# A change to a kernel

A Trainium2 kernel in raw Bass. Each change is traced through the code before it is run; then its result is given, and at the end why.

## The inputs

From the reference program:

~~~python
D_MODEL = 1024
BATCH = 1
SEQ = 256
DEPTH = 2
HEAD_DIM = 64
CHUNK = 64
FOX_HEADS = 4
FOX_BLOCK = 128
GLA_HEADS = 4
GLA_LOWRANK = 16
GLA_TAU = 16.0
RET_HEADS = 4
ROPE_THETA = 10000.0
SSD_HEADS = 8
SSD_GROUPS = 2
SSD_STATE = 64
SSD_CONV = 4
SSD_INNER = SSD_HEADS * HEAD_DIM
SSD_CONV_CH = SSD_INNER + 2 * SSD_GROUPS * SSD_STATE
FOX_W = FOX_HEADS * HEAD_DIM
GLA_W = GLA_HEADS * HEAD_DIM
RET_W = RET_HEADS * HEAD_DIM
N_BRANCH = 4
FFN_HIDDEN = ((8 * D_MODEL + 3 * 256 - 1) // (3 * 256)) * 256
NORM_EPS = 1e-6
IN_SPLITS = (FOX_W, FOX_W, FOX_W, FOX_HEADS,
             GLA_W, GLA_W, GLA_W, GLA_LOWRANK, GLA_W,
             RET_W, RET_W, RET_W, RET_W,
             SSD_INNER, SSD_CONV_CH, SSD_HEADS,
             N_BRANCH * D_MODEL)
N_IN = sum(IN_SPLITS)
GRID_W = 64
CTX_LEN = 256
N_MIXERS = 4
N_MOD = 9
D_FF = 2816
EPS = 1e-6
ROPE_BASE = 10000.0
ROPE_DIM = 64
Q_BLOCK = 128
NEG_INF = -1e30
MLA_HEADS = 8
MLA_Q_RANK = 512
MLA_KV_RANK = 256
NA_KH = 8
def setup_inputs(seed=0):
    out = dict(first_inputs(seed))
    for name, value in second_inputs(seed + 1).items():
        if name != "x":
            out[name + "_2"] = value
    return out
def setup_inputs(seed=0):
    import zlib
    import numpy as np
    out = dict(_drawn_inputs(seed))
    spreads = {}
    factors = {'ln2': 3.012,
     'fox_qn': 8.0,
     'fox_kn': 8.0,
     'gla_b': 2.96,
     'gla_norm': 5.442,
     'ret_norm': 6.031,
     'ssd_conv_b': 6.034,
     'ssd_norm': 3.913,
     'ctx_2': 3.469,
     'mod_b_2': 4.761,
     'norm_g_2': 8.0,
     'final_norm_g_2': 2.799,
     'mla_q_norm_2': 8.0,
     'mla_kv_norm_2': 8.0,
     'mla_w_uq_2': 3.53,
     'swa_sink_2': 8.0}
    for name, (base, spread) in spreads.items():
        noise = np.random.default_rng([zlib.crc32(name.encode()), seed]).standard_normal(out[name].shape)
        drawn = base * np.exp(spread * noise) if base else spread * noise
        out[name] = jnp.asarray(drawn.astype(out[name].dtype))
    for name, factor in factors.items():
        out[name] = (out[name] * factor).astype(out[name].dtype)
    return out
~~~

## The kernel

This version passes the check below. Parts that the changes do not touch are left out, as marked.

~~~python
from contextlib import ExitStack, contextmanager
import numpy as np
import concourse.bass as bass
from concourse import mybir
F32 = mybir.dt.float32
F32R = mybir.dt.float32r
I32 = mybir.dt.int32
ALU = mybir.AluOpType
ACT = mybir.ActivationFunctionType
AX_X = mybir.AxisListType.X
P = 128
D = 1024
KT = D // P
SEQ = 256
TT = SEQ // P
CTX = 256
BOTH = SEQ + CTX
DEPTH = 2
HD = 64
CHUNK = 64
# ... lines 21 to 31 left out
MLA_H = 8
# ... lines 33 to 36 left out
SLOTS = 4
# ... lines 38 to 41 left out
for _name, _n in (("la", 1), ("gkt", 6), ("gkv", 1), ("go", 2), ("gss", 1), ("rs", 4), ("ro", 1), ("rss", 2),
                  ("xt", 4), ("cb", 1), ("yo", 4), ("yss", 3), ("up", 2)):
    GATE_LOTS[_name] = range(_at, _at + _n)
    _at += _n
OPEN = {"proj": 3, "ffi": 3, "down": 3, "qkv": 3, "gate": 0, "wo": 1, "mlao": 1, "swao": 1}
# ... lines 47 to 53 stand in the diff
    _at += _w
N_CONST = _at
C1 = {"decay": (0, HEADS * CAUSAL), "reset": (HEADS * CAUSAL, HEADS * CAUSAL + SEQ)}
N_CONST1 = HEADS * CAUSAL + SEQ
PAR = {}
_at = 0
for _l in range(DEPTH):
    for _name, _w in (("ln1", KT), ("ln2", KT), ("fox_qn", 1), ("fox_kn", 1), ("gla_b", 2), ("gla_norm", 1),
                      ("ret_norm", 1), ("conv_w", XBC_T * CONV), ("conv_b", XBC_T), ("ssd_d", 4),
                      ("ssd_norm", 4), ("fox_bf", 1), ("dt_bias", 1), ("a_log", 1), ("gla_w2", 256)):
        PAR[_name, _l] = (_at, _at + _w)
        _at += _w
for _l in range(DEPTH):
    for _name, _w in (("mod_b", MOD_T), ("norm_g", 3 * KT)):
        PAR[_name, _l] = (_at, _at + _w)
        _at += _w
for _name, _w in (("final_g", KT), ("q_norm", 4), ("kv_norm", 2), ("sink", 16)):
# ... lines 71 to 78 left out
PROJ_ACT = dict([(f"x{i}", i) for i in range(6)] + [("gr0", 0), ("gr1", 1), ("rg0", 2), ("rg1", 3)] + [(f"z{i}", 4 + i) for i in range(4)])
PROJ_DVE = {"fq0": 0, "fq1": 1, "fk0": 2, "fk1": 3, "gq0": 4, "gq1": 5, "gk0": 6, "gk1": 7, "rqa": 8, "rqb": 9, "rka": 10, "rkb": 11}
PROJ_V = {"fv": 0, "gv": 1, "rv": 2}
def mod_positions():
    where, n = {}, 0
    def spread(tag, lots_, step):
        nonlocal n
        for k in range(step - 1, lots_, step):
            if n < DEPTH * MOD_T:
                where[tag, k] = n
                n += 1
    for l in range(DEPTH):
        spread(f"ffi{l}", 2 * FT, 4)
        spread(f"ffo{l}", 3 * KT, 6)
# ... lines 93 to 99 stand in the diff
    assert n == DEPTH * MOD_T
    return where
MOD_BEHIND = mod_positions()
def stage_table():
    order = []
    for l in range(DEPTH):
        order += [(f"proj{l}", len(PROJ_LOTS), 1), (f"gate{l}", 4 * KT, 1),
                  (f"up{l}", 10, 0), (f"wo{l}", KT, 1), (f"ffi{l}", 2 * FT, 1), (f"ffo{l}", 3 * KT, 1)]
# ... lines 108 to 114 stand in the diff
    raw, split, n = [], [], {}
    for tag, lots_, is_split in order:
        n[tag] = lots_
        for k in range(lots_):
            raw.append((tag, k))
# ... lines 120 to 127 left out
class Plan:
    def __init__(self, old=None):
        self.old = old
        self.count, self.event, self.alias, self.banks = {}, {}, {}, {}
        self.taken = set()
    def made(self, sem, key, inc=1):
        self.count[sem] = self.count.get(sem, 0) + inc
        assert (sem, key) not in self.event, (sem, key)
        self.event[sem, key] = self.count[sem]
    def value(self, sem, key):
        return 1 if self.old is None else self.old.event[sem, key]
def build(nc, old, x_in, ctx_in, pos_in, const_in, const1_in, par_in, w_proj, w_gate, w_up, w_out, ffn_in1, ffn_out1,
          mod_w, c_in, ffn_in2, ffn_out2, w_down, w_uq, w_ukv, w_mla_o, w_qkv, w_swa_o, out):
    plan = Plan(old)
    with ExitStack() as ctx:
# ... lines 143 to 147 left out
        def mark(name, key, inc=1):
            plan.made(name, key, inc)
            return sem(name), inc
        def done(name, key):
            if old is not None and (name, key) in old.alias:
                name, key = "free", old.alias[name, key]
            if name == "free":
                name = f"bank{bank_index.get(key, 0)}_free"
            return sem(name), plan.value(name, key)
# ... lines 157 to 163 left out
        def bank_free(key):
            b = ring["n"] % RING
            ring["n"] += 1
            plan.banks[key] = b
            name = f"bank{b}_free"
            before = plan.count.get(name, 0)
            plan.made(name, key)
            return sem(name), before
        def bank_of(key):
            return psum[:, bank_index.get(key, 0), :]
        def freed(key, name=None, event=None):
            assert key not in plan.taken, key
            plan.taken.add(key)
            if name:
                plan.alias[name, event] = key
            return sem(f"bank{bank_index.get(key, 0)}_free"), 1
# ... lines 180 to 196 left out
        HF = sb("HF", [P, KT, BOTH], at=h_at)
# ... lines 198 to 206 left out
        SPARE = sb("SPARE", [P, 8])
        R = sb("R", [P, BOTH])
        const = sb("const", [P, N_CONST])
        par = sb("par", [P, N_PAR])
        MODS = sb("MODS", [P, DEPTH, MOD_T, 2])
# ... lines 212 to 218 stand in the diff
        def cst(name, rows=P):
            if name in C1:
                a, b = C1[name]
                return const1[0:rows, a:b]
            a, b = C[name]
            return const[0:rows, a:b]
# ... lines 225 to 230 left out
        def carve(parts, start=0):
            views, at = {}, start
            for name, *shape in parts:
                size = int(np.prod(shape))
                v = arena[:, at:at + size]
                if len(shape) == 2:
                    v = v.rearrange("p (a b) -> p a b", a=shape[0])
                elif len(shape) == 3:
                    v = v.rearrange("p (a b c) -> p a b c", a=shape[0], b=shape[1])
                views[name] = v
                at += size
            assert at <= ARENA, at
            views["end"] = at
            return views
# ... lines 245 to 263 left out
        S = carve([("S", 2, BOTH)], 2 * FT * BOTH)["S"]
        HIDHI1 = sb("HIDHI1", [P, FT, SEQ], F32R, at=arena_at)
        HIDLO1 = sb("HIDLO1", [P, FT, SEQ], F32R, at=arena_at + FT * SEQ)
        S1 = carve([("S", 2, SEQ)], 2 * FT * SEQ)["S"]
        T1, SQ1 = (carve([("b", KT, SEQ)], at)["b"] for at in (m1["end"], m1["end"] + 6144))
        T2, SQA = (carve([("b", KT, BOTH)], at)["b"] for at in (0, KT * BOTH))
        mg = carve([("tmp", 4, 512)], m1["end"] + 8192)["tmp"]
        def first(tag):
            return tag[0] in ("n1", "n2")
        def h_of(tag):
            return (HHI1, HLO1, T1) if first(tag) else (HHI, HLO, T2)
        def sq_of(tag):
# ... lines 276 to 286 stand in the diff
        def mla_pr(h, qt):
            a = qt * BOTH if qt < 2 else 2 * BOTH + (qt - 2) * CTX
            return b2["PR"][:, h % 2, a:a + (BOTH if qt < 2 else CTX)]
        b3 = carve([("QS", 8, SEQ), ("QX", 8, SEQ), ("KAB", 2, BOTH), ("KR", 2, BOTH), ("TMP", 4, SEQ), ("KZ", 8, BOTH),
# ... lines 291 to 304 left out
        def loaded(tag, k):
            g = RAW_AT[tag, k]
            return sem(f"slot{g % SLOTS}_loaded"), 16 * (g // SLOTS + 1)
# ... lines 308 to 325 left out
        def to_slot(sp, tag, j, src, n=SLOT):
# ... lines 327 to 329 left out
            sp.dma_start(wring[:, g % SLOTS, 0:n], src).then_inc(sem(f"slot{g % SLOTS}_loaded"), 16)
        def stream(sp, tag, src, size=None):
# ... lines 332 to 366 left out
                    stream(sp, "down", tiles(w_down))
                    stream(sp, "uq", tiles(w_uq))
                    stream(sp, "ukv", tiles(w_ukv))
                    stream(sp, "mlao", tiles(w_mla_o))
                else:
                    stream(sp, "qkv", tiles(w_qkv))
# ... lines 373 to 382 left out
        def _(pe):
            ident, ones, heads64 = cst("ident"), cst("ones"), cst("heads64")
# ... lines 385 to 387 left out
            def norm_sum(tag, n):
                pe.wait_ge(*bank_free(("ss", tag)))
                pe.wait_ge(*done("sq_sum", (tag, KT - 1)))
                mm(bank_of(("ss", tag))[:, 0:n], ones, R[:, 0:n], start=True, stop=True).then_inc(*mark("filled", ("ss", tag)))
# ... lines 392 to 395 left out
            def open_wide(tag, keys, widths, h, ready):
                for j, key in enumerate(keys):
                    pe.wait_ge(*lo_ready(tag, j))
                    pe.wait_ge(*bank_free(key))
# ... lines 400 to 411 left out
            def dense_lot(tag, k, n, h):
                pe.wait_ge(*lo_ready(tag, k))
                w = split_blocks(tag, k, KT, P)
                pe.wait_ge(*bank_free((tag, k)))
# ... lines 416 to 421 left out
            def ffn(tag_in, tag_out, tag, n):
                dense(tag_in, n, h_of(tag), lambda c: done("h_ready", (tag, c)))
                hi, lo, _ = hid_of(tag)
                for k in range(LOTS[tag_out]):
# ... lines 426 to 431 left out
                    if k % 3 == 0:
                        pe.wait_ge(*bank_free(tkey))
# ... lines 434 to 438 left out
            def values3(keys, tag, j, part, tiles_, h):
                w = split_blocks(tag, j, KT // 2, 256)
                for tt in range(tiles_):
                    if part == 0:
                        pe.wait_ge(*bank_free(keys + (tt,)))
# ... lines 444 to 515 left out
            def gla_pe(l):
                gates_pe(l, "la")
                pe.wait_ge(*done("glr", l))
                pe.wait_ge(*bank_free(("la", l)))
# ... lines 520 to 527 left out
                pe.wait_ge(*bank_free(("gkt", l)))
# ... lines 529 to 535 left out
                for tt in range(TT):
                    pe.wait_ge(*bank_free(("ga", l, tt)))
# ... lines 538 to 545 left out
                pe.wait_ge(*bank_free(("gkv", l)))
# ... lines 547 to 558 left out
                for t in range(2):
                    pe.wait_ge(*bank_free(("go", l, t)))
# ... lines 561 to 574 left out
            def causal_out(key, val, w):
                for t in range(val[1]):
                    pe.wait_ge(*bank_free(key + (t,)))
# ... lines 578 to 585 left out
            def ret_pe(l):
# ... lines 587 to 590 left out
                for h in range(HEADS):
                    pe.wait_ge(*bank_free(("rs", l, h)))
# ... lines 593 to 603 left out
            def ssd_pe(l):
# ... lines 605 to 607 left out
                pe.wait_ge(*bank_free(("dtt", l)))
# ... lines 609 to 615 left out
                for tt in range(TT):
                    pe.wait_ge(*bank_free(("xt", l, tt)))
# ... lines 618 to 623 left out
                for g in range(2):
                    pe.wait_ge(*bank_free(("cb", l, g)))
# ... lines 626 to 630 left out
                for h in range(SSD_HEADS):
                    pe.wait_ge(*bank_free(("sg", l, h)))
# ... lines 633 to 638 left out
                pe.wait_ge(*bank_free(("yss", l)))
# ... lines 640 to 644 left out
            def merge_pe(l):
# ... lines 646 to 649 left out
                for b in range(10 * KT):
# ... lines 651 to 656 left out
                    if c in (0, 4):
                        pe.wait_ge(*bank_free(key))
                    q = (c // 2 if c < 4 else int(c >= 6)) % 2
                    last = mm(bank_of(key)[:, q * SEQ:q * SEQ + SEQ], w[:, b % 8, :], YBR[:, c, :],
                              start=c in (0, 2, 4, 6), stop=c in (1, 3, 5, 9))
                    if c in (3, 9):
                        last.then_inc(*mark("filled", key))
                        if b % 8 == 7:
                            plan.event["filled", ("lot", tag, j)] = plan.event["filled", key]
# ... lines 666 to 671 stand in the diff
                for part, (a, b) in enumerate(((0, 4), (4, 6))):
                    pe.wait_ge(*bank_free(("mss", part)))
                    bank = bank_of(("mss", part))
# ... lines 675 to 680 stand in the diff
                    w = raw_blocks("uq", j, 8, P)
                    for t in range(2):
                        key = ("uq", 2 * j + t)
                        pe.wait_ge(*bank_free(key))
                        for c in range(4):
                            last = mm(bank_of(key), w[:, 4 * t + c, :], b2["CQ"][:, c, :], start=(c == 0), stop=(c == 3))
                        last.then_inc(*mark("filled", key))
                    plan.event["filled", ("lot", "uq", j)] = plan.event["filled", key]
                pe.wait_ge(*done("mla_c", 5))
                for j in range(2):
                    pe.wait_ge(*loaded("ukv", j))
                    w = raw_blocks("ukv", j, 8, P)
                    for t in range(4):
                        key = ("kn", 4 * j + t)
                        pe.wait_ge(*bank_free(key))
                        for c in range(2):
# ... lines 697 to 702 stand in the diff
                    for kt in range(4):
                        key = ("mv", kt, half)
                        pe.wait_ge(*bank_free(key))
                        for c in range(2):
# ... lines 707 to 737 stand in the diff
                        pe.wait_ge(*done("mla_p", (h, qt)))
                        pe.wait_ge(*bank_free(("mt", h, qt)))
                        bank = bank_of(("mt", h, qt))
                        for kt in range(nk):
                            last = pe.transpose(bank[:, kt * P:kt * P + P], mla_pr(h, qt)[:, kt * P:kt * P + P], ident)
                        last.then_inc(*mark("filled", ("mt", h, qt)))
                def attend(h):
                    pe.wait_ge(*done("mla_pt", (h, 3)))
                    pe.wait_ge(*bank_free(("mo", h)))
# ... lines 747 to 760 left out
            def swa_pe():
                open_wide("qkv", [("sq", j) for j in range(OPEN["qkv"])], [BOTH, BOTH, SEQ], (HHI, HLO), lambda c: done("h_ready", (("b1", 1), c)))
                for j in range(OPEN["qkv"], 12):
                    pe.wait_ge(*lo_ready("qkv", j))
                    if j < 10:
                        pe.wait_ge(*bank_free(("sq", j)))
# ... lines 767 to 773 left out
                def scores(h):
                    j, g = h // 4, h % 4
                    for qt in range(2):
                        q = slice(qt * P, qt * P + P)
                        pe.wait_ge(*bank_free(("ws", h, qt)))
# ... lines 779 to 790 left out
                def transposes(t):
                    for h in (2 * t, 2 * t + 1):
                        for qt in range(2):
                            pe.wait_ge(*done("swa_p", (h, qt)))
                            pe.wait_ge(*bank_free(("wt", h, qt)))
# ... lines 796 to 799 left out
                def attend(t):
                    pe.wait_ge(*bank_free(("wo2", t)))
# ... lines 802 to 839 left out
        def _(act):
# ... lines 841 to 844 left out
            def split(tag, k):
                i = SPLIT_AT[tag, k]
                if i >= SLOTS:
                    act.wait_ge(*lot_done(*SPLIT[i - SLOTS]))
                act.wait_ge(*loaded(tag, k))
                A(whi[:, i % SLOTS, :], wring[:, raw_slot(tag, k), :], ACT.Copy).then_inc(sem("weights_hi"), 1)
# ... lines 851 to 861 left out
            def rsqrt(out_, bank_key, n, count, name, key):
# ... lines 863 to 865 left out
                A(out_, bank[:, 0:n], ACT.Ln, bias=eps, scale=1.0 / count).then_inc(*freed(bank_key))
                act.wait_ge(*done("free", bank_key))
                A(out_, out_, ACT.Exp, scale=-0.5).then_inc(*mark(name, key))
            def ffn(tag_in, tag_out, tag, n, norm, norm_n):
                hi, _, S_ = hid_of(tag)
                for j in range(FT):
                    k, slot = 2 * j + 1, j % 2
                    act.wait_ge(*lot_done(tag_in, k))
                    A(S_[:, slot, 0:n], bank_of((tag_in, k))[:, 0:n], ACT.Silu).then_inc(*freed((tag_in, k), "silu", (tag, j)))
# ... lines 875 to 877 left out
                    A(hi[:, j, 0:n], S_[:, slot, 0:n], ACT.Copy).then_inc(*mark("hid_hi", (tag, j)))
# ... lines 879 to 884 left out
            def project(l):
                tag = f"proj{l}"
                for j, name in enumerate(PROJ_LOTS):
                    if name in PROJ_ACT:
                        dst, key = PROJ_ACT[name], ("p", l, name)
                        act.wait_ge(*lot_done(tag, j))
                        bank = bank_of(key)
                        if name[0] == "x":
                            if (l, dst) == (0, 0):
                                act.wait_ge(*done("conv_pad", 0))
                            A(XP[:, dst, CONV - 1:], bank[:, 0:SEQ], ACT.Copy).then_inc(*freed(key, "xbc", (l, dst)))
                        else:
                            A(SG[:, dst, :], bank[:, 0:SEQ], ACT.Silu).then_inc(*freed(key, "silu_gate", (l, dst)))
# ... lines 898 to 905 left out
            def gate_step(l, before, part=None):
                for k in GATE_LOTS[before] if part is None else [GATE_LOTS[before][part]]:
                    act.wait_ge(*lot_done(f"gate{l}", k))
                    A(gate_places[k // 2][:, k % 2, :], bank_of((f"gate{l}", k))[:, 0:SEQ], ACT.Copy).then_inc(*freed((f"gate{l}", k), "logits", (l, k)))
                    if k + SLOTS < 4 * KT:
                        split_ahead(f"gate{l}", k)
            def softplus_parts(ax, src, name, key, wait):
# ... lines 913 to 915 left out
                A(ax, ax, ACT.Ln, bias=cst("one", ax.shape[0]), scale=1.0).then_inc(*mark(name, key))
            def fox_act(l, j):
# ... lines 918 to 924 left out
                if FOX_SCORES <= j < FOX_SCORES + HEADS:
                    h = j - FOX_SCORES
                    for qt in range(TT):
# ... lines 928 to 933 left out
                        ins.then_inc(*freed(("fs", l, h, qt), "fox_e", (l, h, qt)))
                if FOX_TURNS <= j < FOX_TURNS + HEADS:
                    h = j - FOX_TURNS
                    for qt in range(TT):
# ... lines 938 to 941 left out
                        src = bank[:, 0:P * (qt + 1)].rearrange("p (k q) -> p k q", k=qt + 1)
                        A(PT[:, h, 0:qt + 1, qt * P:qt * P + P], src, ACT.Copy).then_inc(*freed(key, "fox_pt", (l, h, qt)))
                if j == FOX_OUT:
                    for t in range(2):
                        act.wait_ge(*done("filled", ("fo", l, t)))
                        bank = bank_of(("fo", l, t))
                        A(YBR[:, t, :], bank[:, 0:SEQ], ACT.Copy).then_inc(*freed(("fo", l, t), "fox_y", (l, t)))
# ... lines 949 to 965 left out
            def head_values(l, okey, buf, name):
                for t in range(2):
                    act.wait_ge(*done("filled", (okey, l, t)))
                    bank = bank_of((okey, l, t))
                    A(buf["OB"][:, t, :], bank[:, 0:SEQ], ACT.Copy).then_inc(*freed((okey, l, t)))
                    act.wait_ge(*done("free", (okey, l, t)))
# ... lines 972 to 981 left out
            def ssd_act(l):
                gate_step(l, "xt")
                gate_step(l, "cb")
                for g in range(2):
                    act.wait_ge(*done("filled", ("cb", l, g)))
                    bank = bank_of(("cb", l, g))
                    A(d1["CB"][:, g, :], bank[:, 0:CAUSAL], ACT.Copy).then_inc(*freed(("cb", l, g), "ssd_cb", (l, g)))
# ... lines 989 to 996 left out
            def merge_act(l):
# ... lines 998 to 1007 left out
                merged_hi(l, KT - 1)
                for k in range(2, SLOTS):
                    split(f"wo{l}", k)
            def merged_hi(l, m):
# ... lines 1012 to 1025 stand in the diff
                        A(b2["SQ2"][:, t, :], b2["CQ"][:, t, :], ACT.Square).then_inc(*mark("mla_sq", t))
                for part, count in ((0, 512), (1, 256)):
                    rsqrt(b2["RM"][:, part, :], ("mss", part), 512, count, "mla_r", part)
                for t in range(12):
                    key = ("uq", t)
                    act.wait_ge(*done("filled", key))
                    bank = bank_of(key)
                    if t < 8:
                        A(b2["QN"][:, t, :], bank, ACT.Copy).then_inc(*freed(key, "mla_qn", t))
                    else:
                        A(b2["QR"][:, t - 8, :], bank, ACT.Copy).then_inc(*freed(key, "mla_qr", t - 8))
                for h in range(MLA_H):
                    act.wait_ge(*done("filled", ("kn", h)))
                    bank = bank_of(("kn", h))
                    A(b2["KN"][:, h, :], bank, ACT.Copy).then_inc(*freed(("kn", h), "mla_kn", h))
                for kt in range(4):
                    for half in range(2):
                        act.wait_ge(*done("filled", ("mv", kt, half)))
                        bank = bank_of(("mv", kt, half))
                        A(b2["VM"][:, kt, half * 512:half * 512 + 512], bank, ACT.Copy).then_inc(*freed(("mv", kt, half), "mla_v", (kt, half)))
                def exps(h):
                    for qt in range(4):
                        nk = BOTH if qt < 2 else CTX
                        act.wait_ge(*done("mla_nm", (h, qt)))
                        act.wait_ge(*done("filled", ("ms", h, qt)))
# ... lines 1051 to 1054 left out
                        ins.then_inc(*freed(("ms", h, qt), "mla_e", (h, qt)))
                exps(0)
                for h in range(MLA_H):
                    for qt in range(4):
# ... lines 1059 to 1062 left out
                        dst = b2["PTX" if qt < 2 else "PTC"][:, :, (qt % 2) * P:(qt % 2) * P + P]
                        A(dst, bank[:, 0:nk * P].rearrange("p (k q) -> p k q", k=nk), ACT.Copy).then_inc(*freed(key, "mla_pt", (h, qt)))
# ... lines 1065 to 1068 left out
                    A(HHI[:, h, :], bank, ACT.Copy).then_inc(*mark("mla_ohi", h))
# ... lines 1070 to 1072 left out
            def swa_act():
                for j in range(12):
                    act.wait_ge(*lot_done("qkv", j))
                    if j < 2:
                        A(b3["KAB"][:, j, :], bank_of(("sq", j)), ACT.Copy).then_inc(*freed(("sq", j), "swa_kab", j))
                    elif j < 10:
                        A(b3["QS"][:, j - 2, :], bank_of(("sq", j))[:, 0:SEQ], ACT.Copy).then_inc(*freed(("sq", j), "swa_qs", j - 2))
                    elif j == 11:
                        for kt in range(4):
                            A(b3["VS"][:, kt, :], bank_of(("sv", kt))[:, 0:256], ACT.Copy).then_inc(*freed(("sv", kt), "swa_v", kt))
                    split_ahead("qkv", j)
                def exps(t):
                    for h in (2 * t, 2 * t + 1):
                        for qt in range(2):
# ... lines 1087 to 1090 left out
                            A(b3["PR"][:, i, :], bank, ACT.Exp, bias=b3["NM"][:, 0, i:i + 1],
                                        scale=SWA_SCALE, accum_out=b3["RS"][:, 0, i:i + 1]).then_inc(*freed(("ws", h, qt), "swa_e", (h, qt)))
# ... lines 1093 to 1095 left out
                for t in range(8):
                    for h in (2 * t, 2 * t + 1):
                        for qt in range(2):
# ... lines 1099 to 1102 left out
                            A(b3["PTX"][:, q:q + 4, qt * P:qt * P + P],
                                        bank.rearrange("p (k q) -> p k q", k=4), ACT.Copy).then_inc(*freed(key, "swa_pt", (h, qt)))
# ... lines 1105 to 1108 left out
                    A(HHI[:, t, 0:SEQ], bank[:, 0:SEQ], ACT.Copy).then_inc(*mark("swa_ohi", t))
# ... lines 1110 to 1164 left out
        def _(dve):
            v = dve
            TTN, TS, STT = dve.tensor_tensor, dve.tensor_scalar, dve.scalar_tensor_tensor
# ... lines 1168 to 1253 left out
            def project(l):
                tag = f"proj{l}"
                for j, name in enumerate(PROJ_LOTS):
                    key = ("p", l, name)
                    if name in PROJ_DVE:
                        dst = PROJ_DVE[name]
# ... lines 1260 to 1298 left out
                    ln(v.tensor_tensor_scan(CC, cst("ones", HEADS)[:, 0:1].to_broadcast([HEADS, SEQ]), FX, 0.0, ALU.mult, ALU.add))
# ... lines 1300 to 1322 left out
            def gla_dve(l):
# ... lines 1324 to 1378 left out
                ins.then_inc(*freed(("gkv", l), "gla_s", (l, NCHUNK - 1)))
# ... lines 1380 to 1388 left out
            def rope(dst, src, cos, sin, tc, ts):
                bc = lambda t: t.unsqueeze(1).to_broadcast([P, 2, SEQ])
                TTN(tc, src, bc(cos), ALU.mult)
                ln(TTN(ts, src, bc(sin), ALU.mult))
                TTN(dst[:, 0, :], tc[:, 0, :], ts[:, 1, :], ALU.subtract)
                return TTN(dst[:, 1, :], ts[:, 0, :], tc[:, 1, :], ALU.add)
            def ret_dve(l):
# ... lines 1396 to 1404 left out
                for h in range(HEADS):
                    v.wait_ge(*done("filled", ("rs", l, h)))
                    bank = bank_of(("rs", l, h))
                    TTN(r1["RT"][:, h, :], bank[:, 0:CAUSAL], dec[:, h, :], ALU.mult).then_inc(*freed(("rs", l, h), "ret_w", (l, h)))
# ... lines 1409 to 1411 left out
            def ssd_pre(l):
# ... lines 1413 to 1421 left out
                ln(v.tensor_tensor_scan(CS, cst("ones", SSD_HEADS)[:, 0:1].to_broadcast([SSD_HEADS, SEQ]), DA, 0.0, ALU.mult, ALU.add))
# ... lines 1423 to 1430 left out
                v.tensor_copy(small["DTT"], bank[:, 0:2 * TT * SSD_HEADS].rearrange("p (t h) -> p t h", t=2 * TT)).then_inc(*freed(("dtt", l)))
                dve.wait_ge(*done("free", ("dtt", l)))
                for tt in range(TT):
# ... lines 1434 to 1436 left out
                    TTN(d1["XDT"][:, tt, :].rearrange("p (h d) -> p h d", h=SSD_HEADS),
                                  bank.rearrange("p (h d) -> p h d", h=SSD_HEADS), dt, ALU.mult).then_inc(*freed(("xt", l, tt), "ssd_xdt", (l, tt)))
            def ssd_dve(l):
                ssd_pre(l)
                gate_step(l, "cb")
                def segment(h):
# ... lines 1443 to 1445 left out
                    TS(d1["L"][:, h, SEQ:CAUSAL], bank[:, P:SEQ], small["DTT"][:, TT + 1, h:h + 1], 0.0, ALU.add,
                       ALU.min).then_inc(*freed(("sg", l, h), "ssd_seg", (l, h)))
                def masked(g):
                    v.wait_ge(*done("ssd_cb", (l, g)))
                    cb = d1["CB"][:, g, :].rearrange("p (b t) -> p b t", b=3)[:, 0:3:2, :]
                    TTN(cb, cb, cst("tri_up").unsqueeze(1).to_broadcast([P, 2, P]), ALU.mult).then_inc(*mark("ssd_mask", (l, g)))
# ... lines 1452 to 1455 left out
                for h in range(SSD_HEADS):
# ... lines 1457 to 1461 left out
                    TTN(d1["L"][:, h, :], d1["L"][:, h, :], d1["CB"][:, h // 4, :], ALU.mult).then_inc(*mark("ssd_w", (l, h)))
                gate_step(l, "yo")
                for t in range(4):
                    v.wait_ge(*done("filled", ("yo", l, t)))
                    bank = bank_of(("yo", l, t))
                    STT(d1["OD"][:, t, :], XC[:, t, :], col("ssd_d", l, t), bank[:, 0:SEQ], ALU.mult, ALU.add).then_inc(*freed(("yo", l, t)))
                    dve.wait_ge(*done("free", ("yo", l, t)))
                    v.wait_ge(*done("silu_gate", (l, 4 + t)))
                    TTN(d1["OD"][:, t, :], d1["OD"][:, t, :], SG[:, 4 + t, :], ALU.mult).then_inc(*mark("ssd_od", (l, t)))
# ... lines 1471 to 1475 left out
            def merge_dve(l):
                gate_step(l, "up")
                for m in range(KT):
                    if m >= 2:
                        v.wait_ge(*done("merged", (l, m - 2)))
                    for q in range(2):
# ... lines 1482 to 1484 left out
                        TTN(mg[:, 2 * (m % 2) + q, :].rearrange("p (a b) -> p a b", a=2), bank.rearrange("p (a b) -> p a b", a=2),
                            gate_places[2 * m + q], ALU.mult).then_inc(*freed(("up", l, m, q)))
                        dve.wait_ge(*done("free", ("up", l, m, q)))
                    a, b = mg[:, 2 * (m % 2), :], mg[:, 2 * (m % 2) + 1, :]
                    ln(TTN(a, a, b, ALU.add))
                    TTN(a[:, 0:SEQ], a[:, 0:SEQ], a[:, SEQ:512], ALU.add).then_inc(*mark("merged_t", (l, m)))
# ... lines 1491 to 1498 left out
            def merged_lo(l, m):
                v.wait_ge(*done("merged_hi", (l, m)))
                TTN(HLO1[:, m, :], mg[:, 2 * (m % 2), 0:SEQ], HHI1[:, m, :].bitcast(F32), ALU.subtract).then_inc(*mark("merged", (l, m)))
# ... lines 1502 to 1508 left out
            def add_tile(m, bank, key, coef, n, event, l=0):
                if coef is None:
                    TTN(X[:, m, 0:n], X[:, m, 0:n], bank[:, 0:n], ALU.add).then_inc(*freed(key, "x_ready", event))
# ... lines 1512 to 1515 left out
                ins.then_inc(*freed(key, "x_ready", event))
            def ffn(tag_in, tag_out, tag, n, norm, norm_n, coef=None, l=0):
                hi, lo, S_ = hid_of(tag)
                for j in range(FT):
                    k, slot, up = 2 * j + 1, j % 2, (tag_in, 2 * j)
                    v.wait_ge(*done("silu", (tag, j)))
                    TTN(S_[:, slot, 0:n], S_[:, slot, 0:n], bank_of(up)[:, 0:n], ALU.mult).then_inc(*freed(up, "hid_t", (tag, j)))
# ... lines 1523 to 1525 left out
                    TTN(lo[:, j, 0:n], S_[:, slot, 0:n], hi[:, j, 0:n].bitcast(F32), ALU.subtract).then_inc(*mark("hidden", (tag, j)))
# ... lines 1527 to 1532 left out
                    split_ahead(tag_out, k)
                    if k % 3 == 2:
                        add_square(norm, norm_n, m)
            def rope_keys(src, kr, kz, tmp, name):
                ln(rope(kr[:, :, 0:SEQ], src[:, :, 0:SEQ], cst("cos2"), cst("sin2"), tmp[:, 0:2, 0:SEQ], tmp[:, 2:4, 0:SEQ]))
# ... lines 1538 to 1559 stand in the diff
                        v.wait_ge(*done("filled", ("ms", h, qt)))
                        bank = bank_of(("ms", h, qt))
                        ln(v.tensor_reduce(b2["NM"][:, 0, i:i + 1], bank[:, 0:nk], AX_X, ALU.max, negate=True))
                        TS(b2["NM"][:, 0, i:i + 1], b2["NM"][:, 0, i:i + 1], MLA_SCALE, None, ALU.mult).then_inc(*mark("mla_nm", (h, qt)))
                def weights(h):
                    for qt in range(4):
                        i, nk = 4 * (h % 2) + qt, BOTH if qt < 2 else CTX
# ... lines 1567 to 1580 left out
            def attended(key, lo, hi, before, after, h):
                v.wait_ge(*done(before, h))
                TTN(lo, bank_of(key)[:, 0:lo.shape[-1]], hi.bitcast(F32), ALU.subtract).then_inc(*freed(key, after, h))
# ... lines 1584 to 1654 left out
def constants():
    t, t1 = np.zeros((P, N_CONST), np.float32), np.zeros((P, N_CONST1), np.float32)
    def put(name, v):
        a, b = C1[name] if name in C1 else C[name]
        (t1 if name in C1 else t)[:v.shape[0], a:b] = v.reshape(v.shape[0], -1)
    r, c = np.arange(P)[:, None], np.arange(P)[None, :]
# ... lines 1661 to 1666 stand in the diff
    put("chunk_up", ((r <= c) & (r // CHUNK == c // CHUNK)).astype(np.float32))
    put("reset", np.tile(np.arange(SEQ) % CHUNK != 0, (P, 1)).astype(np.float32))
    gamma = np.log(1.0 - 2.0 ** (-5.0 - np.arange(HEADS)))
    rel = np.concatenate([np.arange(SEQ)[None, :] - r, c - r], axis=1)
    put("decay", np.where(rel[:, None, :] >= 0, 0.125 * np.exp(np.maximum(rel, 0)[:, None, :] * gamma[None, :, None]), 0.0))
# ... lines 1672 to 1676 left out
    put("cos2", np.cos(ang))
    put("sin2", np.sin(ang))
# ... lines 1679 to 1685 left out
def kernel(**inputs):
# ... lines 1687 to 1703 left out
    halves = lambda base, heads, step, off: np.concatenate([base + h * step + off + np.arange(32) for h in heads])
    ar = np.arange
# ... lines 1706 to 1717 left out
    for l in range(DEPTH):
        w = g["w_in"][l]
        rows = []
        for name in PROJ_LOTS:
            if name == "misc":
# ... lines 1723 to 1725 left out
                rows.append(lots_of(m, ar(P), 1))
            elif name[3:] == "0":
                rows.append(halved(wide(w, start[name[:2]] + ar(256))))
            elif "." not in name:
                rows.append(lots_of(w, tile_cols(name), 1))
        proj.append(np.concatenate(rows))
        gate.append(lots_of(w, np.concatenate([start["gates"] + q * D + m * P + ar(P) for m in range(KT) for q in range(4)]), 1))
    up = np.stack([asc(lots_of(np.concatenate([g[f"w_up_{b}"][l] for b in "abcd"]), ar(D), 8).reshape(P, 10, SLOT).transpose(1, 0, 2))
# ... lines 1734 to 1744 stand in the diff
        par[:v.shape[0], a:b] = v.reshape(v.shape[0], -1)
    for l in range(DEPTH):
        put("ln1", l, cols_of(g["ln1"][l]))
        put("ln2", l, cols_of(g["ln2"][l]))
        for name in ("fox_qn", "fox_kn", "gla_norm", "ret_norm"):
            put(name, l, np.tile(g[name][l], 2)[:, None])
        put("gla_b", l, cols_of(g["gla_b"][l]))
        put("conv_w", l, g["ssd_conv_w"][l].reshape(CONV, XBC_T, P).transpose(2, 1, 0))
        put("conv_b", l, cols_of(g["ssd_conv_b"][l]))
        put("ssd_d", l, cols_of(np.repeat(g["ssd_d"][l], HD)))
        put("ssd_norm", l, cols_of(g["ssd_norm"][l]))
        put("fox_bf", l, g["fox_bf"][l][:, None])
# ... lines 1757 to 1764 left out
    put("sink", 0, np.tile(g["swa_sink_2"][0], (P, 1)))
# ... lines 1766 to 1799 left out
~~~

## The check

Each version is built for the chip and then run in the instruction-level simulator with its race detector on. The run must end, and the outputs must be finite and agree with the reference within bounds. A version can fail by a data race, a semaphore race, a deadlock, NaN or inf, wrong values, a read of memory that it has not written, or a refusal by the build. The simulator fills memory that was never written with NaN and refuses most reads of bytes that still belong to an earlier tile.

## Change 1, to the kernel above

~~~diff
--- before.py
+++ after.py
@@ -47,7 +47,7 @@
 SCRATCH = 1024
 C = {}
 _at = 0
-for _name, _w in (("ident", P), ("ones", P), ("heads64", P), ("mask_low", P), ("mask_up", P), ("chunk_up", P), ("tri_up", P),
+for _name, _w in (("ident", P), ("ones", P), ("heads64", P), ("turn", P), ("mask_low", P), ("mask_up", P), ("chunk_up", P), ("tri_up", P),
                   ("cos2", SEQ), ("sin2", SEQ),
                   ("inv", 1), ("eps", 1), ("one", 1), ("half", 2), ("half8", 2), ("quarter", 4)):
     C[_name] = (_at, _at + _w)
@@ -93,7 +93,7 @@
     for l in range(DEPTH):
         spread(f"ffi2{l}0", 2 * FT, 2)
         spread(f"ffo2{l}0", 3 * KT, 2)
-        spread("down" if l == 0 else "qkv", 8, 2)
+        spread("down" if l == 0 else "qkv", 7 if l == 0 else 8, 2)
         spread(f"ffi2{l}1", 2 * FT, 2 if l == 0 else 4)
         if l == 0:
             spread(f"ffo2{l}1", 3 * KT, 2)
@@ -108,7 +108,7 @@
     for l in range(DEPTH):
         order += [(f"ffi2{l}0", 2 * FT, 1), (f"ffo2{l}0", 3 * KT, 1)]
         if l == 0:
-            order += [("down", 8, 1), ("uq", 6, 0), ("ukv", 4, 0), ("mlao", 8, 1)]
+            order += [("down", 7, 1), ("uq", 6, 0), ("ukv", 4, 0), ("mlao", 8, 1)]
         else:
             order += [("qkv", 12, 1), ("swao", 8, 1)]
         order += [(f"ffi2{l}1", 2 * FT, 1), (f"ffo2{l}1", 3 * KT, 1)]
@@ -212,7 +212,7 @@
         NAS = sb("NAS", [P, DEPTH, 3 * KT, 2])
         CROW = sb("CROW", [P, 2, D])
         GT = sb("GT", [P, 12, SEQ])
-        ARENA = 24100
+        ARENA = 23600
         arena_at = place["at"]
         arena = sb("arena", [P, ARENA])
         assert place["at"] * 4 <= 229368, place["at"]
@@ -276,11 +276,11 @@
             return SQ1 if first(tag) else SQA if tag[0] == "b2" else SQ
         def hid_of(tag):
             return (HIDHI1, HIDLO1, S1) if first(tag) else (HIDHI, HIDLO, S)
-        b2 = carve([("QN", MLA_H, BOTH), ("QR", 4, BOTH), ("QX", 4, SEQ), ("KN", MLA_H, BOTH), ("KZ", 8, BOTH),
+        b2 = carve([("QN", MLA_H, BOTH), ("QR", 4, BOTH), ("QX", 4, SEQ), ("KN", MLA_H, BOTH), ("KA", 1, BOTH), ("KR", 1, SEQ), ("TMP", 4, SEQ),
                     ("VM", 4, 1024), ("CQ", 6, BOTH), ("PTX", 4, SEQ), ("PTC", 2, SEQ), ("NM", 1, 8), ("RS", 1, 8), ("RC", 1, 8)])
         n = MLA_H * BOTH + 4 * BOTH + 4 * SEQ
         b2.update({k: v for k, v in carve([("SQ2", 6, BOTH)], n).items() if k != "end"})
-        n += MLA_H * BOTH + 8 * BOTH
+        n += MLA_H * BOTH + BOTH + 5 * SEQ
         b2.update({k: v for k, v in carve([("RM", 2, BOTH)], n).items() if k != "end"})
         n += 4 * 1024
         b2.update({k: v for k, v in carve([("PR", 2, 1536)], n).items() if k != "end"})
@@ -666,6 +666,10 @@
                     elif b % 8 == 7:
                         lot_event(last, tag, j)
                 dense(f"wo{l}", SEQ, h_of(("n1", l)), lambda c: done("merged", (l, c)))
+            def turned(key, event, src):
+                pe.wait_ge(*done(*event))
+                pe.wait_ge(*bank_free(key))
+                mm(bank_of(key)[:, 0:SEQ], cst("turn"), src, start=True, stop=True).then_inc(*mark("filled", key))
             def mla_pe():
                 dense("down", BOTH, (HHI, HLO), lambda c: done("h_ready", (("b1", 0), c)))
                 pe.wait_ge(*done("mla_sq", 5))
@@ -675,6 +679,7 @@
                     for k in range(a, b):
                         last = mm(bank, ones, b2["SQ2"][:, k, :], start=(k == a), stop=(k == b - 1))
                     last.then_inc(*mark("filled", ("mss", part)))
+                turned(("tk", 0, 0), ("mla_down", 6), b2["KA"][:, 0, 0:SEQ])
                 pe.wait_ge(*done("mla_c", 3))
                 for j in range(6):
                     pe.wait_ge(*loaded("uq", j))
@@ -697,6 +702,8 @@
                             last = mm(bank_of(key), w[:, 2 * t + c, :], b2["CQ"][:, 4 + c, :], start=(c == 0), stop=(c == 1))
                         last.then_inc(*mark("filled", key))
                     plan.event["filled", ("lot", "ukv", j)] = plan.event["filled", key]
+                for i in range(4):
+                    turned(("tm", i), ("mla_qr", i), b2["QR"][:, i, 0:SEQ])
                 for half in range(2):
                     pe.wait_ge(*loaded("ukv", 2 + half))
                     w = raw_blocks("ukv", 2 + half, 2, 512)
@@ -707,31 +714,26 @@
                             last = mm(bank_of(key), b2["CQ"][:, 4 + c, kt * P:kt * P + P], w[:, c, :], start=(c == 0), stop=(c == 1))
                         last.then_inc(*mark("filled", key))
                     plan.event["filled", ("lot", "ukv", 2 + half)] = plan.event["filled", key]
-                pe.wait_ge(*done("mla_kz", 3))
-                pe.wait_ge(*done("mla_qx", 1))
+                pe.wait_ge(*done("mla_kr", 0))
+                pe.wait_ge(*done("mla_qx", 3))
                 pe.wait_ge(*done("mla_v", (3, 1)))
                 pe.wait_ge(*done("mla_kn", 7))
                 def scores(h):
+                    p, i = slice(HD * (h % 2), HD * (h % 2) + HD), h // 2
+                    KA, KR = b2["KA"][p, 0, :], b2["KR"][p, 0, :]
                     for qt in range(2):
                         q = slice(qt * P, qt * P + P)
                         pe.wait_ge(*bank_free(("ms", h, qt)))
                         bank = bank_of(("ms", h, qt))
                         mm(bank, b2["QN"][:, h, q], b2["KN"][:, h, :], start=True, stop=False)
-                        for ab in range(2):
-                            kz = b2["KZ"][:, 2 * (h % 4) + ab, :]
-                            mm(bank[:, 0:SEQ], b2["QX"][:, 2 * (h // 4) + ab, q], kz[:, 0:SEQ], start=False, stop=False)
-                            last = mm(bank[:, SEQ:BOTH], b2["QR"][:, 2 * (h // 4) + ab, q], kz[:, SEQ:BOTH],
-                                      start=False, stop=(ab == 1))
-                        last.then_inc(*mark("filled", ("ms", h, qt)))
+                        mm(bank[:, 0:SEQ], b2["QX"][p, i, q], KR, start=False, stop=False)
+                        mm(bank[:, SEQ:BOTH], b2["QR"][p, i, q], KA[:, SEQ:BOTH], start=False, stop=True).then_inc(*mark("filled", ("ms", h, qt)))
                     for qt in range(2):
                         q = slice(SEQ + qt * P, SEQ + qt * P + P)
                         pe.wait_ge(*bank_free(("ms", h, 2 + qt)))
                         bank = bank_of(("ms", h, 2 + qt))
                         mm(bank[:, 0:CTX], b2["QN"][:, h, q], b2["KN"][:, h, SEQ:BOTH], start=True, stop=False)
-                        for ab in range(2):
-                            last = mm(bank[:, 0:CTX], b2["QR"][:, 2 * (h // 4) + ab, q],
-                                      b2["KZ"][:, 2 * (h % 4) + ab, SEQ:BOTH], start=False, stop=(ab == 1))
-                        last.then_inc(*mark("filled", ("ms", h, 2 + qt)))
+                        mm(bank[:, 0:CTX], b2["QR"][p, i, q], KA[:, SEQ:BOTH], start=False, stop=True).then_inc(*mark("filled", ("ms", h, 2 + qt)))
                 def transposes(h):
                     for qt in range(4):
                         nk = 4 if qt < 2 else 2
@@ -1012,14 +1014,12 @@
                 act.wait_ge(*done("merged_t", (l, m)))
                 A(HHI1[:, m, :], mg[:, 2 * (m % 2), 0:SEQ], ACT.Copy).then_inc(*mark("merged_hi", (l, m)))
             def mla_act():
-                for t in range(8):
+                for t in range(7):
                     key = ("down", t)
                     act.wait_ge(*lot_done("down", t))
-                    bank = bank_of(key)
-                    dst = b2["CQ"][:, t, :] if t < 6 else b2["QX"][:, 2 * (t - 6):2 * (t - 6) + 2, :]
-                    src = bank if t < 6 else bank.rearrange("p (a b) -> p a b", a=2)
-                    A(dst, src, ACT.Copy).then_inc(*freed(key, "mla_down", t))
-                    if t + SLOTS < 8:
+                    dst = b2["CQ"][:, t, :] if t < 6 else b2["KA"][:, 0, :]
+                    A(dst, bank_of(key), ACT.Copy).then_inc(*freed(key, "mla_down", t))
+                    if t + SLOTS < 7:
                         split_ahead("down", t)
                     if t < 6:
                         act.wait_ge(*done("free", key))
@@ -1538,22 +1538,25 @@
                 ln(v.tensor_copy(kr[:, :, SEQ:BOTH], src[:, :, SEQ:BOTH]))
                 for j in range(4):
                     TS(kz[:, 2 * j:2 * j + 2, :], kr, quarter[:, j:j + 1], None, ALU.mult).then_inc(*mark(name, j))
+            def turn(dst, src, key, a, b):
+                TTN(a, src, cst("cos2"), ALU.mult)
+                v.wait_ge(*done("filled", key))
+                TTN(b, bank_of(key)[:, 0:SEQ], cst("sin2"), ALU.mult).then_inc(*freed(key))
+                v.wait_ge(*done("free", key))
+                return TTN(dst, a, b, ALU.add)
             def mla_dve():
-                KAB = b2["QX"].rearrange("p a b -> p (a b)").rearrange("p (a b) -> p a b", a=2)
-                for k in range(SLOTS):
+                for k in range(7 - SLOTS):
                     split_ahead("down", k)
-                v.wait_ge(*done("mla_down", 7))
-                rope_keys(KAB, HF[:, 0:2, :], b2["KZ"], HF[:, 2:6, :], "mla_kz")
+                turn(b2["KR"][:, 0, :], b2["KA"][:, 0, 0:SEQ], ("tk", 0, 0), b2["TMP"][:, 0, :], b2["TMP"][:, 1, :]).then_inc(*mark("mla_kr", 0))
+                v.wait_ge(*done("mla_kr", 0))
                 for t in range(6):
                     v.wait_ge(*done("mla_r", t // 4))
                     g = col("q_norm", 0, t) if t < 4 else col("kv_norm", 0, t - 4)
                     STT(b2["CQ"][:, t, :], b2["CQ"][:, t, :], g, b2["RM"][:, t // 4, :], ALU.mult, ALU.mult).then_inc(*mark("mla_c", t))
-                for j in range(2):
-                    v.wait_ge(*done("mla_qr", 2 * j + 1))
-                    ins = rope(b2["QX"][:, 2 * j:2 * j + 2, :], b2["QR"][:, 2 * j:2 * j + 2, 0:SEQ], cst("cos2"), cst("sin2"),
-                               HF[:, 2:4, 0:SEQ], HF[:, 4:6, 0:SEQ])
-                    ins.then_inc(*mark("mla_qx", j))
-                    v.wait_ge(*done("mla_qx", j))
+                for i in range(4):
+                    turn(b2["QX"][:, i, :], b2["QR"][:, i, 0:SEQ], ("tm", i), b2["TMP"][:, 2 * (i % 2), :],
+                         b2["TMP"][:, 2 * (i % 2) + 1, :]).then_inc(*mark("mla_qx", i))
+                    v.wait_ge(*done("mla_qx", i))
                 def maxima(h):
                     for qt in range(4):
                         i, nk = 4 * (h % 2) + qt, BOTH if qt < 2 else CTX
@@ -1661,6 +1664,7 @@
     put("ident", (r == c).astype(np.float32))
     put("ones", np.ones((P, P)))
     put("heads64", (r // HD == c // HD).astype(np.float32))
+    put("turn", (r == c - 32) * (c // 32 % 2 == 1) - 1.0 * (r == c + 32) * (c // 32 % 2 == 0))
     put("mask_low", np.where(c <= r, 0.0, NEG))
     put("mask_up", np.where(r <= c, 0.0, NEG))
     put("tri_up", (r <= c).astype(np.float32))
@@ -1734,11 +1738,11 @@
                    for l in range(DEPTH)])
     pairs = np.concatenate([np.concatenate([FF + j * P + ar(P), j * P + ar(P)]) for j in range(FT)])
     uq_cols = np.concatenate([h * 192 + ar(P) for h in range(8)]
-                             + [halves(128, range(4 * j, 4 * j + 4), 192, o) for j in range(2) for o in (0, 32)])
+                              + [h * 192 + P + ar(HD) for h in range(8)])
     ukv = g["mla_w_ukv_2"][0]
     q_cols = np.concatenate([halves(D, range(4), 64, o) for o in (0, 32)]
                             + [halves(0, [j * 4 + gg for j in range(4)], 64, o) for gg in range(4) for o in (0, 32)])
-    down_cols = np.concatenate([ar(768), np.tile(768 + ar(32), 4), np.tile(800 + ar(32), 4)])
+    down_cols = np.concatenate([ar(768), np.tile(768 + ar(HD), 2)])
     par = np.zeros((P, N_PAR), np.float32)
     def put(name, l, v):
         a, b = PAR[name, l]
~~~

### Trace

1. Hunks in order.
   - Constants: adds a 128-column "turn".
   - `mod_positions`: spreads "down" over 7 lots.
   - `stage_table`: gives "down" 7 lots.
   - ARENA goes from 24100 to 23600 words.
   - `b2`: drops KZ, adds KA, KR and TMP, and moves the RM and PR overlays.
   - PE: adds `turned`, used once for ("tk", 0, 0) and four times for ("tm", i). It now waits on `mla_kr` and on `mla_qx` 3, and `scores` uses 64-partition operands.
   - ACT: `mla_act` copies 7 lots, the last into KA.
   - DVE: adds `turn`. `mla_dve` loses its waits on `mla_down` 7 and on `mla_qr`.
   - Host: adds the turn matrix and new `uq_cols` and `down_cols`.

2. Space. The `b2` sizes in words are QN 4096, QR 2048, QX 1024, KN 4096, KA 512, KR 256, TMP 1024, VM 4096, CQ 3072, PTX 1024, PTC 512 and three of 8. They total 21784, under 23600. S ends at 2·22·512 + 1024 = 23552 (FT = 2816/128 = 22), which also fits. The sizes of `m1` and parts of `b3` are left out. The per-partition total changes by about +128 − 500 words, so it shrinks.

3. Do the overlays still line up? SQ2 starts at 7168 and ends at 10240, inside KN (7168 to 11264). RM starts at 7168 + 4096 + 512 + 1280 = 13056, which is where VM starts. PR starts at 17152, the start of CQ, and takes 3072 words, exactly CQ. KA is at 11264 to 11776, clear of SQ2 and RM. The layout is consistent.

4. `assert n == DEPTH * MOD_T` needs 144. The first loop gives 2·(11 + 4) = 30. Layer 0 gives 22 + 12 + 3 + 22 + 12 = 71, and layer 1 offers 22 + 12 + 4 + 11 = 49. The offer is 150, capped at 144, so the assert holds.

5. Is the rotation right? A matmul gives lhsT.T @ rhs. For an even 32-block column c the entry is −1 at r = c + 32, giving −x1. For an odd block it is +1 at r = c − 32, giving x0. Then `TTN(dst, a, b, ALU.add)` forms x0·cos − x1·sin and x1·cos + x0·sin, the old `rope` result. The fill lines of the angle table are left out, but the old layout of four heads by 32 rows used the same tables, which implies a period of 32.

6. Head placement. `h * 192 + P + ar(HD)` puts heads 2i and 2i+1 in tile i at partitions 0 and 64. `np.tile(768 + ar(HD), 2)` puts the key in both halves of KA. `scores` slices both operands with the same `p`, starting at 0 or 64, which are legal row positions. Within one bank the full-K matmul comes first, then one or two matmuls from the same row tile. The Trainium skill's PSUM page reports a collision for different row tiles of one tiling mode in one bank and quadrant; no bank here receives two such tiles without PE's `bank_free` wait between them.

7. Accumulation. The QN matmul has `start=True` over the whole width used. Where two more follow, they add to disjoint halves of that bank, and the last matmul of each bank carries the increment. The matmuls complete in order, so this is sound.

8. Bank ring. PE calls `bank_free` once for tk and once for each tm, and `turn` releases each with `.then_inc(*freed(key))`. One release per use keeps the per-bank counts balanced. A deadlock on tk? PE needs `mla_down` 6, which ACT posts before its rsqrt steps, and DVE then waits for filled tk; neither waits on anything later. For tm, PE needs `mla_qr` i from ACT, and ACT needs only the uq banks filled earlier. DVE reaches the tm turns after `mla_c`, which PE awaits before uq. No cycle appears.

9. Who writes KA before DVE reads it? The writer is ACT at t = 6: `A(dst, bank_of(key), ACT.Copy).then_inc(*freed(key, "mla_down", t))` with dst = KA. The reader on DVE is the first line of `turn`: `TTN(a, src, cst("cos2"), ALU.mult)`, with src = `b2["KA"][:, 0, 0:SEQ]`. The wait `v.wait_ge(*done("filled", key))` stands after that line. The removed block had `v.wait_ge(*done("mla_down", 7))` in front of the old reads.

10. Could the `split_ahead` calls supply the order? DVE runs k = 0, 1, 2, preparing lots 4, 5 and 6. The body of the DVE helper is left out, but PE waits `lo_ready` before it can compute lot k, so the low half of lot 6 precedes the matmul of lot 6. ACT copies lot 6 only after `lot_done("down", 6)`. So the wait in DVE's split of lot 6 cannot depend on the ACT copy of lot 6, as that would be a cycle. DVE then issues the TTN at once, while PE has yet to finish lot 6. The read of KA is unordered with its write and in practice comes before it.

11. What would the read return? Words 11264 to 11520 of the arena lie inside the 22528 words that the preceding wide feed-forward used for HIDHI and HIDLO. They were written, so the bytes are finite stale values, not untouched memory. The `a` term of KR would be wrong as well.

12. The same question for QR. `turn(b2["QX"][:, i, :], b2["QR"][:, i, 0:SEQ], ("tm", i), ...)` begins with the TTN on QR. ACT writes QR[i] at uq tile 8 + i under `mla_qr`. Before the i = 0 turn, DVE's last waits are `mla_kr`, `mla_r` and whatever precedes them. PE computes uq only after `mla_c` 3, so ACT's copy of tile 8 comes later. The `v.wait_ge(*done("mla_qr", 2 * j + 1))` that stood here is removed. A second unordered read, then.

13. Inside `turn` after the wait: b's increment is awaited before the add, and a was issued earlier on the same in-order engine, so the add is covered. PE's read of KA is ordered by `done(*event)`. Only the cosine product lacks a wait.

14. Weighing. The KA read against the ACT copy is unordered on every schedule and is met first. The QR read of the `i = 0` turn follows. Wrong values would come too, but the detector meets the conflicting accesses in KA sooner. No build refusal shows in the printed lines; the unseen ones are the other arena carvings and any reuse of the key ("tk", 0, 0). The forecast is a data race on KA between ACT and DVE.

Verdict before the run: it fails with a data race (chance of passing: 4 in 100).

### Result

The version read memory that it had not written, or went out of bounds.

~~~text
RuntimeError: Attempt to read data for sbuf tensor arena_71 (id: 28) accessed memory that's potentially conflicting with
  - HIDLO_73 (line 185, 
~~~

## Trying a fix

Steps 9 and 12 found it. KA starts at arena word 11264, where `HIDLO` (`HIDLO_73`) starts; DVE's unordered cosine read, through `arena_71`, met those old bytes. The cut message names no reader. A wait on "filled" before it covers KA and all four QR tiles.

~~~diff
--- before.py
+++ after.py
@@ -1540,6 +1540,6 @@
                     TS(kz[:, 2 * j:2 * j + 2, :], kr, quarter[:, j:j + 1], None, ALU.mult).then_inc(*mark(name, j))
             def turn(dst, src, key, a, b):
+                v.wait_ge(*done("filled", key))
                 TTN(a, src, cst("cos2"), ALU.mult)
-                v.wait_ge(*done("filled", key))
                 TTN(b, bank_of(key)[:, 0:SEQ], cst("sin2"), ALU.mult).then_inc(*freed(key))
                 v.wait_ge(*done("free", key))
~~~

PE waits for `mla_down` 6 or `mla_qr` i before each turn matmul, so its "filled" event orders ACT's copy before both DVE products. The same wait puts the TMP writes behind PE's earlier feed-forward reads. No semaphore count or space total changes, and PE never needs the cosine product to fill the bank, so no cycle arises. The remaining risk is a fault in the score slices or left-out lines that the first stop hid. Chance of passing: 87 in 100.

The patched version passed the check.

The run confirms the one-line move; the patched version was not run on a chip. It cures the fault: the awaited bank is filled after `mla_down` 6 or `mla_qr` i. It gives up the overlap of DVE's cosine product with PE's turn matmul. The statement "KA starts at arena word 11264, where `HIDLO` (`HIDLO_73`) starts" rests for HIDLO on a left-out declaration, so it is only likely. No run tested the KA and QR orders apart.

## Why change 1 failed

The rule that decides the case is the check's own: most reads of bytes that still belong to an earlier tile are refused, and this DVE read was one of them. Before the change, the waits on `mla_down` 7 and on `mla_qr` kept DVE's reads behind ACT's copies.

A chip would be harmed (not run): the Trainium skill's overview says that engines synchronize only through semaphores, so DVE could form the cosine term of KR from stale hidden values.

The trace in hindsight. Steps 9 and 10 reached the unordered KA read. The error is in steps 11 and 14. Step 11 says "They were written, so the bytes are finite stale values, not untouched memory", which holds for a chip but ignores the check's refusal of bytes "that still belong to an earlier tile". Step 14 then assumed that "the detector meets the conflicting accesses in KA sooner". Step 10 had already found that in practice the read comes before the ACT write, and step 11 had placed KA inside the hidden buffers. With the check's text, these gave the refused read before any run.

The missing QR wait that step 12 found was real by the code for the `i = 0` turn, and the patched version supplies it, since each tm turn first waits on a bank filled after `mla_qr` i.

To carry over. When a wait is replaced by one on a derived result, check that it, or another wait that gives the same order, stands before every read of the source, not only before the read of the result. If the source's bytes still belong to an earlier tensor and the early read precedes the new write, this checker refuses most such reads as stale.
